# A change to a kernel

A Trainium2 kernel in Tile. Each change is traced through the code before it is run; then its result is given, and at the end why.

## The inputs

From the reference program:

~~~python
D_MODEL = 1024
BATCH = 1
SEQ = 512
DEPTH = 2
GRID_W = 64
CTX_LEN = 256
N_MOD = 6
N_BRANCH = 3
NORM_EPS = 1e-6
RNN_WIDTH = D_MODEL
RNN_BLOCKS = 16
RNN_BLOCK = RNN_WIDTH // RNN_BLOCKS
RNN_CONV = 4
RNN_PAD = (2, 1)
RNN_C = 8.0
ATTN_HEADS = 8
HEAD_DIM = 64
ATTN_WIDTH = ATTN_HEADS * 2 * HEAD_DIM
ROPE_PAIRS_AXIS = HEAD_DIM // 4
ROPE_BASE = 10000.0
Q_BLOCK = 128
CONV_WIDTH = D_MODEL
CONV_K = 31
CONV_PAD = ((CONV_K - 1) // 2, (CONV_K - 1) // 2)
D_FF = -(-8 * D_MODEL // (3 * 256)) * 256
OFF_RX = 0
OFF_K = OFF_RX + RNN_WIDTH
OFF_V = OFF_K + ATTN_WIDTH
CTX_COLS = OFF_V + ATTN_WIDTH
OFF_RG = CTX_COLS
OFF_Q = OFF_RG + RNN_WIDTH
OFF_CV = OFF_Q + ATTN_WIDTH
OFF_CG = OFF_CV + CONV_WIDTH
OFF_G = OFF_CG + CONV_WIDTH
IN_COLS = OFF_G + N_BRANCH * D_MODEL
kernel_name = 'hybrid_rglru_diffattn_conformer_dit'
~~~

The reference program's inputs, by name, type and shape:

~~~text
x: float32 [1, 512, 1024]
c: float32 [1, 1024]
ctx: float32 [1, 256, 1024]
c_ctx: float32 [1024]
w_mod: float32 [2, 1024, 6144]
b_mod: float32 [2, 6144]
g_norm1: float32 [2, 1024]
g_norm2: float32 [2, 1024]
w_in: float32 [2, 1024, 10240]
b_in: float32 [2, 10240]
rnn_conv_w: float32 [2, 4, 1024]
rnn_conv_b: float32 [2, 1024]
rnn_w_a: float32 [2, 2, 16, 64, 64]
rnn_b_a: float32 [2, 2, 1024]
rnn_w_x: float32 [2, 2, 16, 64, 64]
rnn_b_x: float32 [2, 2, 1024]
rnn_lambda: float32 [2, 2, 1024]
w_rnn_o: float32 [2, 1024, 1024]
lambda_qk: float32 [2, 4, 64]
g_subln: float32 [2, 128]
w_attn_o: float32 [2, 1024, 1024]
conv_dw_w: float32 [2, 31, 1024]
conv_dw_b: float32 [2, 1024]
conv_ln_g: float32 [2, 1024]
conv_ln_b: float32 [2, 1024]
w_conv_o: float32 [2, 1024, 1024]
w_out: float32 [2, 1024, 1024]
w_ffn_in: float32 [2, 1024, 5632]
w_ffn_out: float32 [2, 2816, 1024]
g_final: float32 [1024]
~~~

## The kernel

This version passes the check below.

~~~python
import math
from contextlib import ExitStack
import concourse.bass as bass
import concourse.tile as tile
from concourse import bass_utils, mybir
from concourse.masks import make_identity
from concourse._compat import with_exitstack
F32 = mybir.dt.float32
F32R = mybir.dt.float32r
AF = mybir.ActivationFunctionType
ALU = mybir.AluOpType
AX = mybir.AxisListType
PSUM = bass.MemoryType.PSUM
DRAM = bass.MemoryType.DRAM
P = 128
D = 1024
NB = D // P
S = 512
C = 256
TA = S + C
SEG = [(0, S), (S, C)]
DEPTH = 2
EPS = 1e-6
DFF = 2816
CK = 31
O_RX, O_K, O_V, O_RG, O_Q, O_CV, O_CG, O_G = [i * D for i in range(8)]
PG1, PG2, PBIN, PCB, PDB, PGF = 0, 8, 16, 96, 104, 112
PCW, PBA, PBX, PLM, PLG, PLB, PSL = 128, 160, 176, 192, 208, 216, 224
PDW, PBM = 256, 512
NP = 560
LEAD = 12
FILL = [[3, 3, 3, 3, 3, 3, 2, 2, 4, 2], [3, 3, 3, 3, 3, 3, 2, 2, 4, 2]]
FILL_RNN = [[0, 0, 0, 1, 1, 1, 1, 0], [0, 0, 0, 1, 1, 1, 1, 0]]
GELU = math.sqrt(2.0 / math.pi)
SH1, SC1, GA1, SH2, SC2, GA2 = range(6)
@with_exitstack
def kernel_body(ctx: ExitStack, tc: tile.TileContext, x, c, ctxt, c_ctx, w_mod, b_mod, g_norm1, g_norm2,
                       w_in, b_in, rnn_conv_w, rnn_conv_b, rnn_w_a, rnn_b_a, rnn_w_x, rnn_b_x, rnn_lambda, w_rnn_o,
                       lambda_qk, g_subln, w_attn_o, conv_dw_w, conv_dw_b, conv_ln_g, conv_ln_b, w_conv_o,
                       w_out, w_ffn_in, w_ffn_out, g_final, rope_c, rope_s, out, dbg=None):
    nc = tc.nc
    act, vec, pe, sy, gp = nc.scalar, nc.vector, nc.tensor, nc.sync, nc.gpsimd
    dbg = dbg or {}
    cp = ctx.enter_context(tc.tile_pool(name="cp", bufs=1))
    up = ctx.enter_context(tc.tile_pool(name="up", bufs=16))
    ap = ctx.enter_context(tc.tile_pool(name="ap", bufs=16))
    tp = ctx.enter_context(tc.tile_pool(name="tp", bufs=20))
    wp = ctx.enter_context(tc.tile_pool(name="wp", bufs=2))
    sp = ctx.enter_context(tc.tile_pool(name="sp", bufs=24))
    pp = ctx.enter_context(tc.tile_pool(name="pp", bufs=2, space=PSUM))
    dp = ctx.enter_context(tc.tile_pool(name="dp", bufs=1, space=DRAM))
    def ut():
        return up.tile([P, TA], F32R, tag="u", name="u")
    def at(dt=F32R):
        return ap.tile([P, TA], dt, tag="a", name="a")
    def tt(dt=F32):
        return tp.tile([P, 813], dt, tag="t", name="t")
    def ttr():
        return tt(F32R)
    def st(n=8):
        return sp.tile([P, 8], F32, tag="s", name="s")
    turn = [0]
    def sq():
        return pp.tile([P, 1024], F32, tag="sq", name="sq", bufs=2)
    def big():
        turn[0] = 0 if attn[0] else (turn[0] + 1) % 3
        return sq() if turn[0] else pp.tile([P, 1024], F32, tag="big", name="big", bufs=1)
    attn = [False]
    def small():
        return pp.tile([P, 512], F32, tag="small", name="small", bufs=2)
    def raw():
        return wp.tile([P, 1024], F32, tag="raw", name="raw", bufs=3)
    ident = cp.tile([P, P], F32, tag="ident", name="ident")
    make_identity(nc, ident)
    ones = cp.tile([P, P], F32, tag="ones", name="ones")
    gp.memset(ones, 1.0)
    meanv = cp.tile([P, 1], F32, tag="meanv", name="meanv")
    gp.memset(meanv, 1.0 / (32 * D))
    nmeanv = cp.tile([P, 1], F32, tag="nmeanv", name="nmeanv")
    gp.memset(nmeanv, -1.0 / (32 * D))
    epsv = cp.tile([P, 1], F32, tag="epsv", name="epsv")
    gp.memset(epsv, EPS)
    cosT = cp.tile([P, S], F32, tag="cosT", name="cosT")
    sinT = cp.tile([P, S], F32, tag="sinT", name="sinT")
    gws = [cp.tile([P, 4, P], F32, tag=f"gw{i}", name=f"gw{i}") for i in range(2)]
    for g in gws:
        gp.memset(g, 0.0)
    hres = [dp.tile([P, TA], F32, tag=f"hres{j}", name=f"hres{j}") for j in range(NB)]
    thg = [[dp.tile([P, TA], F32, tag=f"thg{r}_{j}", name=f"thg{r}_{j}") for j in range(NB)] for r in range(3)]
    vsp = [dp.tile([P, TA], F32, tag=f"vsp{j}", name=f"vsp{j}") for j in range(NB)]
    part = [dp.tile([P, TA], F32, tag=f"part{j}", name=f"part{j}") for j in range(NB)]
    sT = cp.tile([P, NB, 32], F32, tag="sT", name="sT")
    gp.memset(sT, 0.0)
    crow = raw()
    sy.dma_start(crow[0:8, 0:P], c.rearrange("o (b p) -> (o b) p", p=P))
    sy.dma_start(crow[8:16, 0:P], c_ctx.rearrange("(b p) -> b p", p=P))
    cps = small()
    pe.transpose(cps[:, 0:16], crow[0:16, 0:P], ident[0:16, 0:16])
    act.activation(sT[:, :, 0:2], cps[:, 0:16].rearrange("p (v b) -> p b v", v=2), AF.Silu)
    class L:
        pass
    def load_params(l):
        r = L()
        rt = raw()
        gp.memset(rt[:, 0:640], 0.0)
        def rows(g, r0, src, n):
            sy.dma_start(rt[r0:r0 + n, g * P:(g + 1) * P], src)
        def v1(a):
            return a.rearrange("(b p) -> b p", p=P)
        def v2(a):
            return a.rearrange("k (b p) -> (k b) p", p=P)
        rows(0, PG1, v1(g_norm1[l]), 8)
        rows(0, PG2, v1(g_norm2[l]), 8)
        rows(0, PBIN, v1(b_in[l]), 80)
        rows(0, PCB, v1(rnn_conv_b[l]), 8)
        rows(0, PDB, v1(conv_dw_b[l]), 8)
        rows(0, PGF, v1(g_final), 8)
        rows(1, PCW - P, v2(rnn_conv_w[l]), 32)
        rows(1, PBA - P, v2(rnn_b_a[l]), 16)
        rows(1, PBX - P, v2(rnn_b_x[l]), 16)
        rows(1, PLM - P, v2(rnn_lambda[l]), 16)
        rows(1, PLG - P, v1(conv_ln_g[l]), 8)
        rows(1, PLB - P, v1(conv_ln_b[l]), 8)
        rows(1, PSL - P, g_subln[l:l + 1], 1)
        dwr = v2(conv_dw_w[l])
        rows(2, 0, dwr[0:128], 128)
        rows(3, 0, dwr[128:248], 120)
        rows(4, 0, v1(b_mod[l]), 48)
        ps = big()
        for g in range(5):
            pe.transpose(ps[:, g * P:(g + 1) * P], rt[:, g * P:(g + 1) * P], ident)
        r.p = cp.tile([P, NP], F32, tag=f"par{l}", name=f"par{l}")
        vec.tensor_copy(r.p, ps[:, 0:NP])
        for c0, c1, f in ((PBIN + O_CG // P, PBIN + 80, 0.5), (PBA, PLM, 0.5), (PDW, PDW + 248, 0.5),
                          (PBIN + O_Q // P, PBIN + O_CV // P, 0.125)):
            vec.tensor_scalar_mul(r.p[:, c0:c1], r.p[:, c0:c1], f)
        lam_init = 0.8 - 0.6 * math.exp(-0.3 * l)
        r.sl = cp.tile([P, 1], F32, tag=f"sl{l}", name=f"sl{l}")
        vec.tensor_scalar_mul(r.sl, r.p[:, PSL:PSL + 1], 1.0 - lam_init)
        lm = r.p[:, PLM:PLM + 16]
        def t16(n):
            return cp.tile([P, 16], F32, tag=f"sf{n}", name=f"sf{n}")
        ab, w, z, z2, q = t16(0), t16(1), t16(2), t16(3), t16(4)
        act.activation(ab, lm, AF.Abs)
        act.activation(w, ab, AF.Exp, scale=-1.0)
        vec.tensor_scalar_add(z, w, 2.0)
        vec.reciprocal(z, z)
        vec.tensor_mul(z, z, w)
        vec.tensor_mul(z2, z, z)
        vec.tensor_scalar(q, z2, 1.0 / 17, 1.0 / 15, op0=ALU.mult, op1=ALU.add)
        for k in (13, 11, 9, 7, 5, 3):
            vec.tensor_mul(q, q, z2)
            vec.tensor_scalar_add(q, q, 1.0 / k)
        vec.tensor_mul(q, q, z2)
        vec.scalar_tensor_tensor(q, q, 1.0, z, op0=ALU.add, op1=ALU.mult)
        vec.tensor_scalar(w, lm, -1.0, 0.0, op0=ALU.mult, op1=ALU.max)
        vec.scalar_tensor_tensor(q, q, 2.0, w, op0=ALU.mult, op1=ALU.add)
        r.c2 = cp.tile([P, 16], F32, tag=f"c2{l}", name=f"c2{l}")
        r.c4 = cp.tile([P, 16], F32, tag=f"c4{l}", name=f"c4{l}")
        vec.tensor_scalar_mul(r.c2, q, -4.0)
        vec.tensor_scalar_mul(r.c4, q, -8.0)
        lq = raw()[:, 0:256]
        sy.dma_start(lq, lambda_qk[l:l + 1].rearrange("o a d -> o (a d)").to_broadcast([P, 256]))
        lpr = raw()[:, 0:P].rearrange("p (a d) -> p a d", a=2)
        l4 = lq.rearrange("p (a b d) -> p a b d", a=2, b=2)
        vec.tensor_mul(lpr, l4[:, :, 0, :], l4[:, :, 1, :])
        ls = st()
        vec.tensor_reduce(ls[:, 0:2], lpr, axis=AX.X, op=ALU.add)
        act.activation(ls[:, 0:2], ls[:, 0:2], AF.Exp)
        r.nl = cp.tile([P, 1], F32, tag=f"nl{l}", name=f"nl{l}")
        vec.tensor_sub(r.nl, ls[:, 1:2], ls[:, 0:1])
        vec.tensor_scalar_add(r.nl, r.nl, -lam_init)
        r.mod = cp.tile([P, 48, 2], F32, tag=f"mod{l}", name=f"mod{l}")
        r.A = [cp.tile([P, 8, 2], F32, tag=f"A{l}{i}", name=f"A{l}{i}") for i in range(2)]
        return r
    def mod_steps(l, r, ch):
        ps = small()
        for k in range(NB):
            rt = raw()
            sy.dma_start(rt, w_mod[l, k * P:(k + 1) * P, ch * D:(ch + 1) * D])
            for q in range(4):
                pe.matmul(ps[32 * q:32 * q + 32, 0:256], sT[:, k, :], rt[:, q * 256:(q + 1) * 256],
                          start=(k == 0), stop=(k == NB - 1))
            yield
        ev = tt()
        act.copy(ev[:, 0:256], ps[:, 0:256])
        ps2 = small()
        for h in range(2):
            pe.transpose(ps2[:, h * P:(h + 1) * P], ev[:, h * P:(h + 1) * P], ident)
        dst = r.mod[:, ch * 8:(ch + 1) * 8, :].rearrange("p (q h) v -> p h q v", h=2)
        src = ps2[:, 0:256].rearrange("p (h q r) -> p h q r", h=2, q=4)
        bm = r.p[:, PBM + ch * 8:PBM + (ch + 1) * 8].rearrange("p (q h) -> p h q", h=2)
        for v in range(2):
            vec.tensor_add(dst[:, :, :, v], src[:, :, :, v], bm)
        if ch in (SC1, SC2):
            i = 0 if ch == SC1 else 1
            g = r.p[:, (PG1, PG2)[i]:(PG1, PG2)[i] + 8]
            for v in range(2):
                vec.scalar_tensor_tensor(r.A[i][:, :, v], r.mod[:, ch * 8:(ch + 1) * 8, v], 1.0, g,
                                         op0=ALU.add, op1=ALU.mult)
    background = []
    def tick():
        while background:
            try:
                next(background[0])
                return
            except StopIteration:
                background.pop(0)
    def drain(g):
        while True:
            try:
                next(g)
            except StopIteration as e:
                return e.value
    def wload(w, r0, nk, c0):
        rt = raw()
        n = nk * P
        sy.dma_start(rt[:, 0:n].rearrange("p (k c) -> p k c", c=P),
                     w[r0:r0 + n, c0:c0 + P].rearrange("(k p) c -> p k c", p=P))
        return rt
    def wsplit(rt, nk, later=None):
        n = nk * P
        hi = wp.tile([P, 1024], F32R, tag="whi", name="whi")
        lo = wp.tile([P, 1024], F32R, tag="wlo", name="wlo")
        act.copy(hi[:, 0:n], rt[:, 0:n])
        if later is None:
            vec.tensor_sub(lo[:, 0:n], rt[:, 0:n], hi[:, 0:n].bitcast(F32))
        else:
            later.append(lambda: vec.tensor_sub(lo[:, 0:n], rt[:, 0:n], hi[:, 0:n].bitcast(F32)))
        return hi, lo
    def kstep(ps, x, hi, lo, k, nk, segs):
        ws = slice(k * P, (k + 1) * P)
        xh, xl = x
        for i, (a, b) in enumerate(((hi, xh), (hi, xl), (lo, xh))):
            for s0, n in segs:
                pe.matmul(ps[:, s0:s0 + n], a[:, ws], b[:, s0:s0 + n],
                          start=(k == 0 and i == 0), stop=(k == nk - 1 and i == 2))
    def gemm_steps(xs, w, r0, c0, segs):
        nk = len(xs)
        with tc.high_priority():
            hi, lo = wsplit(wload(w, r0, nk, c0), nk)
        ps = big()
        for k in range(nk):
            kstep(ps, xs[k], hi, lo, k, nk, segs)
            if k % 2 == 1 and k < nk - 1:
                yield 1
        tick()
        return ps
    def gemm(*args):
        return drain(gemm_steps(*args))
    def split(src, T, pool_tile, bias=0.0, scale=1.0):
        hi, lo = pool_tile(), pool_tile()
        if not isinstance(bias, float):
            act.activation(hi[:, 0:T], src, AF.Identity, bias=bias, scale=1.0)
            vec.scalar_tensor_tensor(lo[:, 0:T], src, bias, hi[:, 0:T].bitcast(F32), op0=ALU.add, op1=ALU.subtract)
        elif isinstance(scale, float) and scale == 1.0:
            act.copy(hi[:, 0:T], src)
            vec.tensor_sub(lo[:, 0:T], src, hi[:, 0:T].bitcast(F32))
        else:
            act.activation(hi[:, 0:T], src, AF.Identity, bias=0.0, scale=scale)
            vec.scalar_tensor_tensor(lo[:, 0:T], src, scale, hi[:, 0:T].bitcast(F32), op0=ALU.mult, op1=ALU.subtract)
        return hi, lo
    def colsum(fn, T, coef):
        segs = [s for s in SEG if s[0] < T]
        acc = big()
        for j in range(NB):
            b = fn(j)
            q = 32 * (j % 4)
            for s0, n in segs:
                pe.matmul(acc[q:q + 32, s0:s0 + n], ones[:, 0:32], b[:, s0:s0 + n], start=(j < 4), stop=(j >= 4))
        ev = tt()
        act.copy(ev[:, 0:T], acc[:, 0:T])
        ps = small()
        for b in range(T // P):
            pe.matmul(ps[:, b:b + 1], ev[:, b * P:(b + 1) * P], coef, start=True, stop=True)
        return ps[:, 0:T // P]
    def bcast(cols, T):
        ps = big()
        for b in range(T // P):
            dg = sp.tile([P, P], F32, tag="dg", name="dg", bufs=3)
            vec.tensor_scalar_mul(dg, ident, cols[:, b:b + 1])
            pe.matmul(ps[:, b * P:(b + 1) * P], ones, dg, start=True, stop=True)
        return ps
    def rstd_of(fn, T):
        ms = colsum(fn, T, meanv)
        n = T // P
        r = st()
        act.activation(r[:, 0:n], ms, AF.Sqrt, bias=epsv)
        r2 = st()
        vec.reciprocal(r2[:, 0:n], r[:, 0:n])
        return bcast(r2, T)
    def square(src, T):
        sq = tt()
        act.activation(sq[:, 0:T], src, AF.Square)
        return sq
    def norm_mod(h, T, r, i, segs):
        rs = rstd_of(lambda j: square(h[j][:, 0:T], T), T)
        sh = r.mod[:, (SH1, SH2)[i] * 8:(SH1, SH2)[i] * 8 + 8, :]
        us = []
        for j in range(NB):
            tmp = tt()
            hi, lo = ut(), ut()
            for v, (s0, n) in enumerate(segs):
                ss = slice(s0, s0 + n)
                vec.scalar_tensor_tensor(tmp[:, ss], h[j][:, ss], r.A[i][:, j, v:v + 1], rs[:, ss],
                                         op0=ALU.mult, op1=ALU.mult)
                act.activation(hi[:, ss], tmp[:, ss], AF.Identity, bias=sh[:, j, v:v + 1], scale=1.0)
                vec.scalar_tensor_tensor(lo[:, ss], tmp[:, ss], sh[:, j, v:v + 1], hi[:, ss].bitcast(F32),
                                         op0=ALU.add, op1=ALU.subtract)
            us.append((hi, lo))
        return us
    prm = [load_params(0)]
    h = [tt() for _ in range(NB)]
    for tb in range(6):
        xr = raw()
        sy.dma_start(xr, x[0, tb * P:(tb + 1) * P, :] if tb < 4 else ctxt[0, (tb - 4) * P:(tb - 3) * P, :])
        pst = big()
        for j in range(NB):
            pe.transpose(pst[:, j * P:(j + 1) * P], xr[:, j * P:(j + 1) * P], ident)
        for j in range(NB):
            if j < 4:
                act.copy(h[j][:, tb * P:(tb + 1) * P], pst[:, j * P:(j + 1) * P])
            else:
                vec.tensor_copy(h[j][:, tb * P:(tb + 1) * P], pst[:, j * P:(j + 1) * P])
    for j in range(NB):
        sy.dma_start(hres[j], h[j][:, 0:TA])
    drain(mod_steps(0, prm[0], 0))
    drain(mod_steps(0, prm[0], 1))
    sy.dma_start(cosT, rope_c)
    sy.dma_start(sinT, rope_s)
    for l in range(DEPTH):
        r = prm[l]
        co = l < DEPTH - 1
        T = TA if co else S
        segs = SEG if co else SEG[:1]
        def pb(off, b):
            i = PBIN + off // P + b
            return r.p[:, i:i + 1]
        def dump(name, ts, n):
            if name in dbg and l == dbg["l"]:
                for j, t in enumerate(ts):
                    o = t
                    if isinstance(t, tuple):
                        o = tt()
                        vec.tensor_add(o[:, 0:n], t[0][:, 0:n].bitcast(F32), t[1][:, 0:n].bitcast(F32))
                    sy.dma_start(dbg[name][j * P:(j + 1) * P, 0:n], o[:, 0:n])
        u = norm_mod(h, TA, r, 0, SEG)
        dump("u", u, TA)
        def gate_block(br, b):
            g = gemm(u, w_in[l], 0, O_G + br * D + b * P, segs)
            gs = tt()
            act.activation(gs[:, 0:T], g[:, 0:T], AF.Tanh, bias=pb(O_G + br * D, b), scale=0.5)
            sy.dma_start(thg[br][b][:, 0:T], gs[:, 0:T])
        def value_block(hd):
            v = gemm(u, w_in[l], 0, O_V + hd * P, SEG)
            vs = tt()
            act.activation(vs[:, 0:TA], v[:, 0:TA], AF.Identity, bias=pb(O_V, hd), scale=1.0)
            vt = big()
            for kb in range(6):
                pe.transpose(vt[:, kb * P:(kb + 1) * P], vs[:, kb * P:(kb + 1) * P], ident)
            vtm = tt()
            act.copy(vtm[:, 0:TA], vt[:, 0:TA])
            sy.dma_start(vsp[hd], vtm[:, 0:TA])
        fill = []
        for b in range(NB):
            fill += [(value_block, b), (gate_block, 2, b), (gate_block, 0, b)]
        fill += [(gate_block, 1, b) for b in range(NB)]
        def filler(q, n=1):
            for _ in range(n):
                if q:
                    f = q.pop(0)
                    f[0](*f[1:])
        if l == 0:
            background.extend(mod_steps(0, r, ch) for ch in (GA1, SH2, SC2, GA2))
        z = []
        for b in range(NB):
            cv = gemm(u, w_in[l], 0, O_CV + b * P, segs)
            cg = gemm(u, w_in[l], 0, O_CG + b * P, segs)
            cvs, th, zp = tt(), tt(), tt()
            act.activation(cvs[:, 0:T], cv[:, 0:T], AF.Identity, bias=pb(O_CV, b), scale=1.0)
            act.activation(th[:, 0:T], cg[:, 0:T], AF.Tanh, bias=pb(O_CG, b), scale=0.5)
            gp.memset(zp[:, 0:15], 0.0)
            gp.memset(zp[:, 527:542], 0.0)
            if co:
                gp.memset(zp[:, 798:813], 0.0)
            for s0, n in segs:
                d0 = 15 if s0 == 0 else 542
                vec.scalar_tensor_tensor(zp[:, d0:d0 + n], th[:, s0:s0 + n], 1.0, cvs[:, s0:s0 + n],
                                         op0=ALU.add, op1=ALU.mult)
            W = 783 if co else 512
            acc = tt()
            vec.tensor_scalar(acc[:, 0:W], zp[:, 0:W], r.p[:, PDW + b:PDW + b + 1], r.p[:, PDB + b:PDB + b + 1],
                              op0=ALU.mult, op1=ALU.add)
            for k in range(1, CK - 1):
                i = PDW + k * 8 + b
                vec.scalar_tensor_tensor(acc[:, 0:W], zp[:, k:k + W], r.p[:, i:i + 1], acc[:, 0:W],
                                         op0=ALU.mult, op1=ALU.add)
            k = CK - 1
            i = PDW + k * 8 + b
            zc = at(F32)
            for s0, n in segs:
                d0 = 0 if s0 == 0 else 527
                vec.scalar_tensor_tensor(zc[:, s0:s0 + n], zp[:, d0 + k:d0 + k + n], r.p[:, i:i + 1],
                                         acc[:, d0:d0 + n], op0=ALU.mult, op1=ALU.add)
            z.append(zc)
            filler(fill, FILL[l][b])
        ac, ar, aa, ms, held = [], [], [], [], []
        early, late, heads, todo = [], [], {}, []
        nq = T // P
        def wide():
            return pp.tile([P, 1024], F32, tag="big", name="big", bufs=1)
        def norm_lane():
            n = T // P
            acc, ev, mc, rs = [], [], st(), st()
            def add(j, src):
                q = 32 * (j % 4)
                if j == 0:
                    acc.append(wide())
                for s0, w in segs:
                    pe.matmul(acc[-1][q:q + 32, s0:s0 + w], ones[:, 0:32], src[:, s0:s0 + w],
                              start=(j < 4), stop=(j >= 4))
            def evac():
                ev.append(tt())
                act.copy(ev[-1][:, 0:T], acc[-1][:, 0:T])
            def turn(coef):
                acc.append(small())
                for b in range(n):
                    pe.matmul(acc[-1][:, b:b + 1], ev[-1][:, b * P:(b + 1) * P], coef, start=True, stop=True)
            def mean():
                act.copy(mc[:, 0:n], acc[-1][:, 0:n])
            def spread(cols):
                acc.append(wide())
                for b in range(n):
                    dg = sp.tile([P, P], F32, tag="dg", name="dg", bufs=3)
                    vec.tensor_scalar_mul(dg, ident, cols[:, b:b + 1])
                    pe.matmul(acc[-1][:, b * P:(b + 1) * P], ones, dg, start=True, stop=True)
            sqs = {}
            def center(j):
                vec.tensor_add(z[j][:, 0:T], z[j][:, 0:T], acc[-1][:, 0:T])
            def square_(j):
                sqs[j] = tt()
                act.activation(sqs[j][:, 0:T], z[j][:, 0:T], AF.Square)
            def root():
                act.activation(rs[:, 0:n], acc[-1][:, 0:n], AF.Sqrt, bias=epsv)
                vec.reciprocal(rs[:, 0:n], rs[:, 0:n])
            n1 = {}
            def silu(j):
                n1[j] = tt()
                vec.tensor_mul(n1[j][:, 0:T], z[j][:, 0:T], acc[-1][:, 0:T])
                act.activation(n1[j][:, 0:T], n1[j][:, 0:T], AF.Silu, bias=r.p[:, PLB + j:PLB + j + 1],
                               scale=r.p[:, PLG + j:PLG + j + 1])
            def parts(j):
                ac.append(split(n1.pop(j)[:, 0:T], T, at))
            head = [lambda j=j: add(j, z[j]) for j in range(NB - 1)]
            tail = [lambda: add(NB - 1, z[NB - 1]), None, evac, None, lambda: turn(nmeanv), None, mean, None,
                    lambda: spread(mc), None]
            tail += [lambda j=j: center(j) for j in range(NB)]
            for j in range(NB + 2):
                if j < NB:
                    tail.append(lambda j=j: square_(j))
                if j > 1:
                    tail.append(lambda j=j: add(j - 2, sqs.pop(j - 2)))
            tail += [None, evac, None, lambda: turn(meanv), None, root, None, None, None, lambda: spread(rs), None]
            for j in range(NB):
                tail += [lambda j=j: silu(j), lambda j=j: parts(j)]
            return head, tail
        class Block:
            pass
        blocks = {}
        def rx_job(b):
            k = blocks[b] = Block()
            k.gw = gws[b % 2]
            def start():
                for g, wsrc in ((0, rnn_w_a), (2, rnn_w_x)):
                    for e in range(2):
                        sy.dma_start(k.gw[64 * e:64 * e + 64, g:g + 2, 64 * e:64 * e + 64],
                                     wsrc[l, :, 2 * b + e].rearrange("d i o -> i d o"))
            def cw(i):
                return r.p[:, PCW + i * 8 + b:PCW + i * 8 + b + 1]
            def done(rx):
                xp = k.xp = tt()
                gp.memset(xp[:, 0:2], 0.0)
                gp.memset(xp[:, 514:516], 0.0)
                gp.memset(xp[:, 772:773], 0.0)
                act.activation(xp[:, 2:514], rx[:, 0:S], AF.Identity, bias=pb(O_RX, b), scale=1.0)
                act.activation(xp[:, 516:772], rx[:, S:TA], AF.Identity, bias=pb(O_RX, b), scale=1.0)
            def one():
                k.a0 = tt()
                vec.tensor_scalar(k.a0[:, 0:770], k.xp[:, 0:770], cw(0), r.p[:, PCB + b:PCB + b + 1],
                                  op0=ALU.mult, op1=ALU.add)
            def tap(i):
                vec.scalar_tensor_tensor(k.a0[:, 0:770], k.xp[:, i:770 + i], cw(i), k.a0[:, 0:770],
                                         op0=ALU.mult, op1=ALU.add)
            def last(s0, n):
                if s0 == 0:
                    k.xr = tt()
                d0 = 0 if s0 == 0 else 514
                vec.scalar_tensor_tensor(k.xr[:, s0:s0 + n], k.xp[:, d0 + 3:d0 + 3 + n], cw(3), k.a0[:, d0:d0 + n],
                                         op0=ALU.mult, op1=ALU.add)
                if s0:
                    del k.a0, k.xp
            def after(rx):
                done(rx)
                early.extend([one, lambda: tap(1), lambda: tap(2), lambda: last(*SEG[0]), lambda: last(*SEG[1])])
            return u, w_in[l], 0, O_RX + b * P, SEG, start, after
        def rg_job(b):
            k = blocks[b]
            def done(rg):
                k.ge = tt()
                act.activation(k.ge[:, 0:T], rg[:, 0:T], AF.Identity, bias=pb(O_RG, b), scale=1.0)
                early.extend([g1, g2, g3, g4, g5])
                late.extend(late_steps(b))
            def g1():
                k.gx = tt()
                vec.tensor_mul(k.gx[:, 0:T], k.ge[:, 0:T], k.ge[:, 0:T])
            def g2():
                vec.tensor_scalar(k.gx[:, 0:T], k.gx[:, 0:T], GELU * 0.044715, GELU, op0=ALU.mult, op1=ALU.add)
            def g3():
                vec.tensor_mul(k.gx[:, 0:T], k.gx[:, 0:T], k.ge[:, 0:T])
            def g4():
                act.activation(k.gx[:, 0:T], k.gx[:, 0:T], AF.Tanh)
            def g5():
                vec.scalar_tensor_tensor(k.ge[:, 0:T], k.gx[:, 0:T], 1.0, k.ge[:, 0:T], op0=ALU.add, op1=ALU.mult)
                del k.gx
            return u, w_in[l], 0, O_RG + b * P, segs, None, done
        def late_steps(b):
            k = blocks[b]
            k.th, k.ti, k.al, k.tl = [None] * 2, [None] * 2, [None] * 2, [None] * 2
            A = slice(0, TA)
            def gate(g):
                k.ps = wide()
                for s0, n in SEG:
                    pe.matmul(k.ps[:, s0:s0 + n], k.gw[:, g, :], k.xr[:, s0:s0 + n], start=True, stop=True)
            def bend(to, d, base):
                to[d] = tt()
                hb = r.p[:, base + d * 8 + b:base + d * 8 + b + 1]
                act.activation(to[d][:, A], k.ps[:, A], AF.Tanh, bias=hb, scale=0.5)
                del k.ps
            def t_log(d):
                c2 = r.c2[:, d * 8 + b:d * 8 + b + 1]
                k.tl[d] = tt()
                act.activation(k.tl[d][:, A], k.th[d][:, A], AF.Tanh, bias=c2, scale=c2)
            def decay(d):
                c2 = r.c2[:, d * 8 + b:d * 8 + b + 1]
                k.al[d] = tt()
                act.activation(k.al[d][:, A], k.th[d][:, A], AF.Exp, bias=c2, scale=c2)
            def decay2(d):
                c4 = r.c4[:, d * 8 + b:d * 8 + b + 1]
                act.activation(k.th[d][:, A], k.th[d][:, A], AF.Exp, bias=c4, scale=c4)
            def t_in(d):
                vec.scalar_tensor_tensor(k.ti[d][:, A], k.ti[d][:, A], 1.0, k.xr[:, A], op0=ALU.add, op1=ALU.mult)
                if d:
                    del k.xr
            def expm1(d):
                vec.scalar_tensor_tensor(k.tl[d][:, A], k.th[d][:, A], 1.0, k.tl[d][:, A], op0=ALU.add, op1=ALU.mult)
                k.th[d] = None
            def root(d):
                act.activation(k.tl[d][:, A], k.tl[d][:, A], AF.Sqrt, scale=-0.25)
            def b_in_(d):
                vec.tensor_mul(k.ti[d][:, A], k.ti[d][:, A], k.tl[d][:, A])
            def scan(d, ctx_part):
                hh, al, ti = k.tl[d], k.al[d], k.ti[d]
                s0, n = SEG[1 if ctx_part else 0]
                sl = slice(s0, s0 + n)
                if d == 0:
                    init = 0.0 if ctx_part else hh[:, TA - 1:TA]
                    vec.tensor_tensor_scan(hh[:, sl], al[:, sl], ti[:, sl], init, op0=ALU.mult, op1=ALU.add)
                else:
                    init = 0.0 if ctx_part else hh[:, S:S + 1]
                    vec.tensor_tensor_scan(hh[:, sl][:, ::-1], al[:, sl][:, ::-1], ti[:, sl][:, ::-1], init,
                                           op0=ALU.mult, op1=ALU.add)
                if not ctx_part:
                    k.al[d] = k.ti[d] = None
            def join():
                vec.tensor_add(k.tl[0][:, 0:T], k.tl[0][:, 0:T], k.tl[1][:, 0:T])
                k.tl[1] = None
            def gated():
                o = k.tl[0]
                vec.scalar_tensor_tensor(o[:, 0:T], o[:, 0:T], 0.5, k.ge[:, 0:T], op0=ALU.mult, op1=ALU.mult)
                del k.ge
            def out():
                if b < 2:
                    held.append(k)
                else:
                    parts(k)
            res = []
            for d in range(2):
                res += [lambda d=d: gate(d), lambda d=d: bend(k.th, d, PBA), None,
                        lambda d=d: gate(2 + d), lambda d=d: bend(k.ti, d, PBX),
                        lambda d=d: t_log(d), lambda d=d: decay(d), lambda d=d: decay2(d),
                        lambda d=d: t_in(d), lambda d=d: expm1(d)]
            res += [lambda: root(0), lambda: root(1)]
            for d in range(2):
                res += [lambda d=d: b_in_(d), lambda d=d: scan(d, True), lambda d=d: scan(d, False)]
            return res + [join, gated, out]
        def parts(k):
            ar.append(split(k.tl[0][:, 0:T], T, at))
            k.tl[0] = None
        def c_job(b):
            ld = []
            def start():
                ld.append(tt())
                sy.dma_start(ld[0][:, 0:T], thg[2][b][:, 0:T])
            def done(ps):
                g = ld.pop()
                vec.scalar_tensor_tensor(g[:, 0:T], g[:, 0:T], 1.0, ps[:, 0:T], op0=ALU.add, op1=ALU.mult)
                sy.dma_start(part[b][:, 0:T], g[:, 0:T])
                if b == NB - 1:
                    while held:
                        parts(held.pop(0))
            return ac, w_conv_o[l], 0, b * P, segs, start, done
        def r_job(b):
            ld = []
            def start():
                for src in (thg[0][b], part[b]):
                    t = tt()
                    sy.dma_start(t[:, 0:T], src[:, 0:T])
                    ld.append(t)
            def done(ps):
                g, pr = ld
                vec.scalar_tensor_tensor(g[:, 0:T], g[:, 0:T], 1.0, ps[:, 0:T], op0=ALU.add, op1=ALU.mult)
                vec.tensor_add(g[:, 0:T], g[:, 0:T], pr[:, 0:T])
                sy.dma_start(part[b][:, 0:T], g[:, 0:T])
                ld.clear()
            return ar, w_rnn_o[l], 0, b * P, segs, start, done
        def gate_job(br, b):
            def done(ps):
                gs = tt()
                act.activation(gs[:, 0:T], ps[:, 0:T], AF.Tanh, bias=pb(O_G + br * D, b), scale=0.5)
                sy.dma_start(thg[br][b][:, 0:T], gs[:, 0:T])
            return u, w_in[l], 0, O_G + br * D + b * P, segs, None, done
        def value_job(hd):
            def done(v):
                vs = tt()
                act.activation(vs[:, 0:TA], v[:, 0:TA], AF.Identity, bias=pb(O_V, hd), scale=1.0)
                def turn():
                    vt = wide()
                    for kb in range(6):
                        pe.transpose(vt[:, kb * P:(kb + 1) * P], vs[:, kb * P:(kb + 1) * P], ident)
                    vtm = tt()
                    act.copy(vtm[:, 0:TA], vt[:, 0:TA])
                    sy.dma_start(vsp[hd], vtm[:, 0:TA])
                early.extend([None, None, turn])
            return u, w_in[l], 0, O_V + hd * P, SEG, None, done
        def fill_jobs(n):
            res = []
            for _ in range(min(n, len(fill))):
                f = fill.pop(0)
                res.append(value_job(f[1]) if f[0] is value_block else gate_job(*f[1:]))
            return res
        def flush(n):
            stage = None
            while todo and n > 0 and stage in (None, todo[0][1]):
                _, stage, f = todo.pop(0)
                f()
                n -= 1
        def rope_split(hd, t, n):
            sw, hi, lo = tt(), ttr(), ttr()
            def swap(q):
                act.copy(sw[32 * q:32 * q + 32, 0:S], t[32 * (q ^ 1):32 * (q ^ 1) + 32, 0:S])
            todo.extend((hd, s, f) for s, f in [
                (0, lambda: swap(0)), (0, lambda: swap(1)), (0, lambda: swap(2)), (0, lambda: swap(3)),
                (1, lambda: vec.tensor_mul(t[:, 0:S], t[:, 0:S], cosT)),
                (1, lambda: vec.tensor_mul(sw[:, 0:S], sw[:, 0:S], sinT)),
                (1, lambda: vec.tensor_add(t[:, 0:S], t[:, 0:S], sw[:, 0:S])),
                (2, lambda: act.copy(hi[:, 0:n], t[:, 0:n])),
                (3, lambda: vec.tensor_sub(lo[:, 0:n], t[:, 0:n], hi[:, 0:n].bitcast(F32)))])
            return hi, lo
        def q_job(hd):
            def done(ps):
                qs = tt()
                act.activation(qs[:, 0:T], ps[:, 0:T], AF.Identity, bias=pb(O_Q, hd), scale=0.125)
                heads[hd] = [rope_split(hd, qs, T)]
            return u, w_in[l], 0, O_Q + hd * P, segs, None, done
        def k_job(hd):
            def done(ps):
                ks = tt()
                act.activation(ks[:, 0:TA], ps[:, 0:TA], AF.Identity, bias=pb(O_K, hd), scale=1.0)
                heads[hd].append(rope_split(hd, ks, TA))
            return u, w_in[l], 0, O_K + hd * P, SEG, None, done
        def product_stream(jobs):
            raws, ws = {}, {}
            def load(i):
                if i < len(jobs) and i not in raws:
                    raws[i] = wload(*jobs[i][1:2], jobs[i][2], NB, jobs[i][3])
            def prep(i):
                if i < len(jobs) and i not in ws:
                    load(i)
                    ws[i] = wsplit(raws[i], NB, los)
            los = []
            prep(0)
            los.pop()()
            load(1)
            load(2)
            for i, (xs, w, r0, c0, sg, start, done) in enumerate(jobs):
                if i in marks:
                    marks[i]()
                if start:
                    start()
                hi, lo = ws[i]
                ps = big() if i >= first else sq()
                nk = NB
                for k in range(nk):
                    while len(xs) <= k:
                        pop(norm or late)
                    kstep(ps, xs[k], hi, lo, k, nk, sg)
                    if k == 2:
                        prep(i + 1)
                        load(i + 3)
                    if k == 4 and los:
                        los.pop()()
                    if k == nk - 1:
                        done(ps)
                    yield 1
        def scores(hd, qt):
            qhl, khl = heads[hd][0:2]
            ksegs = SEG if qt < 4 else SEG[1:]
            k0 = ksegs[0][0]
            kw = TA - k0
            sps = [sq(), sq()]
            qsl = slice(qt * P, (qt + 1) * P)
            for s0, n in ksegs:
                for i, (qq, kk) in enumerate(((0, 0), (0, 1), (1, 0))):
                    for m in range(2):
                        mr = slice(64 * m, 64 * m + 64)
                        pe.matmul(sps[m][:, s0:s0 + n], qhl[qq][mr, qsl], khl[kk][mr, s0:s0 + n],
                                  start=(i == 0), stop=(i == 2))
            mx, sm, f = st(), st(), st()
            es = [tt(), tt()]
            def expo(m):
                act.activation(es[m][:, 0:kw], sps[m][:, k0:TA], AF.Exp, bias=mx[:, m:m + 1],
                               accum_out=sm[:, m:m + 1])
            def combine():
                vec.reciprocal(f[:, 0:2], sm[:, 0:2])
                vec.scalar_tensor_tensor(f[:, 2:3], f[:, 1:2], sm[:, 0:1], r.nl, op0=ALU.mult, op1=ALU.mult)
                vec.scalar_tensor_tensor(es[0][:, 0:kw], es[1][:, 0:kw], f[:, 2:3], es[0][:, 0:kw],
                                         op0=ALU.mult, op1=ALU.add)
            for m in range(2):
                vec.tensor_reduce(mx[:, m:m + 1], sps[m][:, k0:TA], axis=AX.X, op=ALU.max, negate=True)
            expo(0)
            return es[0], f, kw, lambda: expo(1), combine
        def turn_weights(w, kw, between):
            wt = tt()
            for g0 in range(0, kw, S):
                n = min(S, kw - g0)
                tps = small()
                for i in range(0, n, P):
                    pe.transpose(tps[:, i:i + P], w[:, g0 + i:g0 + i + P], ident)
                act.copy(wt[:, g0:g0 + n], tps[:, 0:n])
                if g0 == 0:
                    between()
            return wt
        def mix(hd, qt, wt, f, kw):
            vtm, osb, ssq = heads[hd][2:5]
            nk = kw // P
            ops = small()
            for i in range(nk):
                vb = 6 - nk + i
                pe.matmul(ops[:, 0:P], wt[:, i * P:(i + 1) * P], vtm[:, vb * P:(vb + 1) * P],
                          start=(i == 0), stop=(i == nk - 1))
            oq = osb[:, qt * P:(qt + 1) * P]
            vec.tensor_scalar_mul(oq, ops[:, 0:P], f[:, 0:1])
            jk = sp.tile([P, P], F32, tag="dg", name="jk", bufs=3)
            act.activation(jk, oq, AF.Square, accum_out=ssq[:, qt:qt + 1])
        def head_norm(hd):
            osb, ssq = heads[hd][3:5]
            ms2, rr, t1 = st(), st(), st()
            ss = slice(0, nq)
            def one():
                vec.tensor_scalar(ms2[:, ss], ssq[:, ss], 1.0 / P, EPS, op0=ALU.mult, op1=ALU.add)
            def two():
                act.activation(rr[:, ss], ms2[:, ss], AF.Ln)
                act.activation(rr[:, ss], rr[:, ss], AF.Exp, scale=-0.5)
            def three():
                vec.tensor_mul(t1[:, ss], rr[:, ss], rr[:, ss])
                vec.scalar_tensor_tensor(t1[:, ss], t1[:, ss], -0.5, ms2[:, ss], op0=ALU.mult, op1=ALU.mult)
                vec.scalar_tensor_tensor(rr[:, ss], t1[:, ss], 1.5, rr[:, ss], op0=ALU.add, op1=ALU.mult)
                for qt in range(nq):
                    oq = osb[:, qt * P:(qt + 1) * P]
                    gp.tensor_scalar_mul(oq, oq, rr[:, qt:qt + 1])
            return [one, two, three, lambda: head_out(hd)]
        def head_out(hd):
            osb = heads[hd][3]
            hi, lo = at(), at()
            for g0, gn in ((0, 4), (4, 2)):
                if g0 >= nq:
                    break
                ot = small()
                for i in range(gn):
                    pe.transpose(ot[:, i * P:(i + 1) * P], osb[:, (g0 + i) * P:(g0 + i + 1) * P], ident)
                sl = slice(g0 * P, (g0 + gn) * P)
                act.activation(hi[:, sl], ot[:, 0:gn * P], AF.Identity, bias=0.0, scale=r.sl)
                vec.scalar_tensor_tensor(lo[:, sl], ot[:, 0:gn * P], r.sl, hi[:, sl].bitcast(F32),
                                         op0=ALU.mult, op1=ALU.subtract)
            aa.append((hi, lo))
        tiles = [(hd, qt) for hd in range(NB) for qt in range(nq)]
        n_conv, n_norm = FILL[l][NB:]
        jobs, marks, due_late = fill_jobs(n_conv), {}, []
        with_norm = len(jobs)
        jobs += [rx_job(0), rg_job(0)] + fill_jobs(n_norm) + [rx_job(1), rg_job(1)]
        due_late.append(len(jobs))
        jobs += [c_job(b) for b in range(NB)]
        due_late.append(len(jobs))
        for b in range(2, NB):
            jobs += [rx_job(b), rg_job(b)]
            due_late.append(len(jobs))
            jobs += fill_jobs(FILL_RNN[l][b])
        jobs += [q_job(0), k_job(0)]
        first = len(jobs)
        due_late.append(first)
        jobs += [r_job(b) for b in range(NB)]
        for hd in range(1, NB):
            jobs += [q_job(hd), k_job(hd)]
        jobs += fill_jobs(len(fill))
        n_steps = 8 * len(jobs)
        due, at_step = [], 8.0 * first
        for hd, qt in tiles:
            share = 16 / nq if co is False else (1.75 if qt < 4 else 4.5)
            if hd == 0:
                share *= 5
            due.append((at_step + 0.3 * share + LEAD, at_step + share + LEAD))
            at_step += share
        due.append((n_steps, n_steps))
        side = product_stream(jobs)
        done_steps = 0
        def fill_to(n):
            nonlocal done_steps
            while done_steps + 0.5 < n and next(side, None) is not None:
                done_steps += 1
        def nothing():
            pass
        def pop(lane):
            f = lane.pop(0)
            if f is not None:
                f()
        with tc.manual_schedule(engines={mybir.EngineType.PE, mybir.EngineType.Activation, mybir.EngineType.DVE}):
            norm_head, norm = norm_lane()
            while norm_head:
                pop(norm_head)
            while done_steps < 8 * first:
                fill_to(done_steps + 1)
                if early:
                    pop(early)
                if done_steps > 8 * with_norm and norm:
                    pop(norm)
                elif late and done_steps > 8 * with_norm:
                    end = min(8 * d for d in due_late + [n_steps] if 8 * d > done_steps)
                    for _ in range(-(-len(late) // (end - done_steps))):
                        pop(late)
                flush(1)
            while early:
                pop(early)
            while late:
                pop(late)
            dump("zc", ac, T)
            dump("ar", ar, T)
            attn[0] = True
            fill_to(8 * first + LEAD)
            while todo:
                flush(9)
            before, after = None, []
            for i, it in enumerate(tiles + [None]):
                cur, expo1, combine = None, nothing, nothing
                if it is not None:
                    hd, qt = it
                    if qt == 0:
                        while len(heads.get(hd, ())) < 2:
                            fill_to(done_steps + 1)
                        while todo and todo[0][0] <= hd:
                            flush(1)
                        vtm = tt()
                        sy.dma_start(vtm[:, 0:TA], vsp[hd])
                        heads[hd] += [vtm, tt(), st()]
                    if i in (0, 1):
                        act.preload_act_table_set("natural_log_exp_and_others")
                    w, f, kw, expo1, combine = scores(hd, qt)
                    cur = (it, w, f, kw)
                    flush(2)
                fill_to(due[i][0])
                if before is None:
                    expo1()
                    combine()
                else:
                    (bh, bq), w, f, kw = before
                    wt = turn_weights(w, kw, expo1)
                    combine()
                    if after:
                        after.pop(0)()
                    flush(2)
                    fill_to(due[i][1])
                    mix(bh, bq, wt, f, kw)
                    if after:
                        after.pop(0)()
                    if bq == nq - 1:
                        after = head_norm(bh)
                        after.pop(0)()
                    flush(2)
                before = cur
            fill_to(n_steps)
            while todo:
                flush(9)
            while after:
                after.pop(0)()
        attn[0] = False
        dump("aa", aa, T)
        def project_steps(ys, w, br, stage):
            for b in range(NB):
                g = tt()
                sy.dma_start(g[:, 0:T], thg[br][b][:, 0:T])
                if stage > 0:
                    pr = tt()
                    sy.dma_start(pr[:, 0:T], part[b][:, 0:T])
                ps = yield from gemm_steps(ys, w, 0, b * P, segs)
                o = g
                vec.scalar_tensor_tensor(o[:, 0:T], g[:, 0:T], 1.0, ps[:, 0:T], op0=ALU.add, op1=ALU.mult)
                if stage > 0:
                    vec.tensor_add(o[:, 0:T], o[:, 0:T], pr[:, 0:T])
                if stage < 2:
                    sy.dma_start(part[b][:, 0:T], o[:, 0:T])
                else:
                    ms.append(split(o[:, 0:T], T, ut, scale=0.5))
                yield 1
        drain(project_steps(aa, w_attn_o[l], 1, 2))
        def resid(dst, ps, old, ga, j):
            for v, (s0, n) in enumerate(segs):
                ss = slice(s0, s0 + n)
                vec.scalar_tensor_tensor(dst[:, ss], ps[:, ss], r.mod[:, ga * 8 + j, v:v + 1], old[:, ss],
                                         op0=ALU.mult, op1=ALU.add)
        h = []
        for j in range(NB):
            hj = tt()
            sy.dma_start(hj[:, 0:T], hres[j][:, 0:T])
            ps = gemm(ms, w_out[l], 0, j * P, segs)
            resid(hj, ps, hj, GA1, j)
            h.append(hj)
        dump("h1", h, T)
        u = norm_mod(h, T, r, 1, segs)
        parts = [(0, 8), (8, 7), (15, 7)]
        if l == 0:
            prm.append(load_params(1))
            background.extend(mod_steps(1, prm[1], ch) for ch in range(6))
        def ffn_in(f):
            g = gemm(u, w_ffn_in[l], 0, f * P, segs)
            p = gemm(u, w_ffn_in[l], 0, DFF + f * P, segs)
            s = tt()
            act.activation(s[:, 0:T], g[:, 0:T], AF.Silu)
            vec.tensor_mul(s[:, 0:T], p[:, 0:T], s[:, 0:T])
            return s
        pend = []
        for pi, (f0, fn) in enumerate(parts):
            fs = [split(s[:, 0:T], T, at) for s in pend]
            for f in range(f0 + len(pend), f0 + fn):
                fs.append(split(ffn_in(f)[:, 0:T], T, at))
            pend = [ffn_in(f0 + fn)] if pi < 2 else []
            for j in range(NB):
                ps = gemm(fs, w_ffn_out[l], f0 * P, j * P, segs)
                resid(h[j], ps, h[j], GA2, j)
                if co and pi == 2:
                    sy.dma_start(hres[j][:, 0:T], h[j][:, 0:T])
        while background:
            tick()
        dump("h2", h, T)
    rs = rstd_of(lambda j: square(h[j][:, 0:S], S), S)
    for j in range(NB):
        y = tt()
        vec.scalar_tensor_tensor(y[:, 0:S], h[j][:, 0:S], prm[0].p[:, PGF + j:PGF + j + 1], rs[:, 0:S],
                                 op0=ALU.mult, op1=ALU.mult)
        ps = small()
        for tb in range(4):
            pe.transpose(ps[:, tb * P:(tb + 1) * P], y[:, tb * P:(tb + 1) * P], ident)
        o = tt()
        act.copy(o[:, 0:S], ps[:, 0:S])
        sy.dma_start(out[0, :, j * P:(j + 1) * P].rearrange("(b p) c -> p b c", p=P),
                     o[:, 0:S].rearrange("p (b c) -> p b c", c=P))
_INS = ['x', 'c', 'ctx', 'c_ctx', 'w_mod', 'b_mod', 'g_norm1', 'g_norm2', 'w_in', 'b_in', 'rnn_conv_w', 'rnn_conv_b',
        'rnn_w_a', 'rnn_b_a', 'rnn_w_x', 'rnn_b_x', 'rnn_lambda', 'w_rnn_o', 'lambda_qk', 'g_subln', 'w_attn_o',
        'conv_dw_w', 'conv_dw_b', 'conv_ln_g', 'conv_ln_b', 'w_conv_o', 'w_out', 'w_ffn_in', 'w_ffn_out', 'g_final']
_OUTS = [((1, S, D), 'float32')]
def rope_tables():
    import numpy as np
    f = np.float32
    r = np.repeat(np.arange(S // 64, dtype=f), 64)
    col = np.tile(np.arange(64, dtype=f), S // 64)
    inv = np.power(f(10000.0), -np.arange(16, dtype=f) / f(16)).astype(f)
    ang = np.concatenate([r[:, None] * inv, col[:, None] * inv], axis=-1)
    cs, sn = np.cos(ang).astype(f).T, np.sin(ang).astype(f).T
    return (np.ascontiguousarray(np.concatenate([cs] * 4)), np.ascontiguousarray(np.concatenate([-sn, sn, -sn, sn])))
def kernel(**inputs):
    import numpy as _np
    import concourse.bacc as _bacc
    import concourse.tile as _tile
    from concourse import mybir as _mybir
    from concourse.bass_utils import run_bass_kernel_spmd as _run
    nc = _bacc.Bacc("TRN2", target_bir_lowering=False, num_devices=1)
    arrays, args = {}, []
    consts = dict(zip(('rope_c', 'rope_s'), rope_tables()))
    for name in _INS + ['rope_c', 'rope_s']:
        a = _np.ascontiguousarray(consts[name] if name in consts else inputs[name])
        arrays[f"in_{name}_dram"] = a
        args.append(nc.dram_tensor(f"in_{name}_dram", a.shape, _mybir.dt.from_np(a.dtype), kind="ExternalInput").ap())
    for i, (shape, dtype) in enumerate(_OUTS):
        dt = _mybir.dt.from_np(_np.dtype(dtype))
        args.append(nc.dram_tensor(f"out_{i}_dram", shape, dt, kind="ExternalOutput").ap())
    with _tile.TileContext(nc, schedule_with_timeline_sim=True) as tc:
        kernel_body(tc, *args)
    r = _run(nc, [arrays], core_ids=[0])
    got = tuple(r.results[0][f"out_{i}_dram"] for i in range(len(_OUTS)))
    return got[0]
~~~

## The check

Each version is built for the chip and then run in the instruction-level simulator with its race detector on. The run must end, and the outputs must be finite and agree with the reference within bounds. A version can fail by a data race, a semaphore race, a deadlock, NaN or inf, wrong values, a read of memory that it has not written, or a refusal by the build. The simulator fills memory that was never written with NaN and refuses most reads of bytes that still belong to an earlier tile. Tile gives a tile its slot at its first write; tiles of one tag take their slots in the order in which the code first writes them, while other ready work may be reordered; a deadlock over slots is found when the kernel is built.

## Change 1, to the kernel above

~~~diff
--- before.py
+++ after.py
@@ -29,7 +29,7 @@
 PDW, PBM = 256, 512
 NP = 560
 LEAD = 12
-FILL = [[3, 3, 3, 3, 3, 3, 2, 2, 4, 2], [3, 3, 3, 3, 3, 3, 2, 2, 4, 2]]
+FILL = [[3, 3, 3, 3, 2, 2, 2, 2, 3, 5], [3, 3, 3, 3, 2, 2, 2, 2, 3, 5]]
 FILL_RNN = [[0, 0, 0, 1, 1, 1, 1, 0], [0, 0, 0, 1, 1, 1, 1, 0]]
 GELU = math.sqrt(2.0 / math.pi)
 SH1, SC1, GA1, SH2, SC2, GA2 = range(6)
@@ -405,7 +405,7 @@
             z.append(zc)
             filler(fill, FILL[l][b])
         ac, ar, aa, ms, held = [], [], [], [], []
-        early, late, heads, todo = [], [], {}, []
+        early, late, heads, todo, c_done = [], [], {}, [], [0]
         nq = T // P
         def wide():
             return pp.tile([P, 1024], F32, tag="big", name="big", bufs=1)
@@ -444,9 +444,10 @@
                 act.activation(rs[:, 0:n], acc[-1][:, 0:n], AF.Sqrt, bias=epsv)
                 vec.reciprocal(rs[:, 0:n], rs[:, 0:n])
             n1 = {}
-            def silu(j):
+            def scaled(j):
                 n1[j] = tt()
                 vec.tensor_mul(n1[j][:, 0:T], z[j][:, 0:T], acc[-1][:, 0:T])
+            def silu(j):
                 act.activation(n1[j][:, 0:T], n1[j][:, 0:T], AF.Silu, bias=r.p[:, PLB + j:PLB + j + 1],
                                scale=r.p[:, PLG + j:PLG + j + 1])
             def parts(j):
@@ -461,8 +462,13 @@
                 if j > 1:
                     tail.append(lambda j=j: add(j - 2, sqs.pop(j - 2)))
             tail += [None, evac, None, lambda: turn(meanv), None, root, None, None, None, lambda: spread(rs), None]
-            for j in range(NB):
-                tail += [lambda j=j: silu(j), lambda j=j: parts(j)]
+            for j in range(NB + 2):
+                if j < NB:
+                    tail.append(lambda j=j: scaled(j))
+                if 0 < j <= NB:
+                    tail.append(lambda j=j: silu(j - 1))
+                if j > 1:
+                    tail.append(lambda j=j: parts(j - 2))
             return head, tail
         class Block:
             pass
@@ -578,11 +584,10 @@
                 o = k.tl[0]
                 vec.scalar_tensor_tensor(o[:, 0:T], o[:, 0:T], 0.5, k.ge[:, 0:T], op0=ALU.mult, op1=ALU.mult)
                 del k.ge
-            def out():
-                if b < 2:
+                if c_done[0] < NB:
                     held.append(k)
                 else:
-                    parts(k)
+                    early.extend([None, None, None, lambda: parts(k)])
             res = []
             for d in range(2):
                 res += [lambda d=d: gate(d), lambda d=d: bend(k.th, d, PBA), None,
@@ -592,7 +597,7 @@
             res += [lambda: root(0), lambda: root(1)]
             for d in range(2):
                 res += [lambda d=d: b_in_(d), lambda d=d: scan(d, True), lambda d=d: scan(d, False)]
-            return res + [join, gated, out]
+            return res + [join, gated]
         def parts(k):
             ar.append(split(k.tl[0][:, 0:T], T, at))
             k.tl[0] = None
@@ -605,7 +610,8 @@
                 g = ld.pop()
                 vec.scalar_tensor_tensor(g[:, 0:T], g[:, 0:T], 1.0, ps[:, 0:T], op0=ALU.add, op1=ALU.mult)
                 sy.dma_start(part[b][:, 0:T], g[:, 0:T])
-                if b == NB - 1:
+                c_done[0] += 1
+                if c_done[0] == NB:
                     while held:
                         parts(held.pop(0))
             return ac, w_conv_o[l], 0, b * P, segs, start, done
~~~

### Trace

1. The diff in order.
   - `FILL`: counts of fill blocks run inline, as convolution-phase jobs (entry 8) and as norm-phase jobs (entry 9). This touches which of `value_block`/`gate_block` become jobs, and so the PSUM tags `big` and `sq`.
   - `c_done = [0]`: a Python counter.
   - `silu` is split into `scaled` (VectorE, reads the `spread` PSUM tile) and `silu` (ScalarE). Tag `t` in `tp`.
   - `norm` tail: `scaled`, `silu`, `parts` staggered by one index each.
   - `out` is merged into `gated`. `held` is chosen by `c_done`, otherwise `parts(k)` goes to `early` behind three `None`.
   - `c_job.done` increments `c_done` and releases `held` at 8.

2. Fill totals. `fill` holds 8·3 + 8 = 32 entries: indices 3b, 3b+1, 3b+2 are value b, gate 2 b, gate 0 b; indices 24 to 31 are gate 1. The old row is 22 inline + 4 + 2 + 4 from `FILL_RNN` = 32. The new row is 3·4 + 2·4 = 20 inline, + 3 + 5 + 4 = 32. The totals agree and nothing is left for the closing `fill_jobs(len(fill))`.

3. Which entries moved. Old inline indices 0 to 21 end with index 21, value 7, so every value head ran inline through `value_block` and no `value_job` was ever made. New inline indices 0 to 19 end with gate 2 of block 6. The convolution jobs are then index 20 (gate 0, 6), index 21 (value 7) and index 22 (gate 2, 7). The norm jobs are gate 0 7 and gate 1 0 to 3. `value_job(7)` is therefore newly exercised, as job 1 of the stream, in both layers. `thg[2][7]` and `thg[0][7]` are still stored before `c_job(7)` and `r_job(7)` load them.

4. What `value_job(7)` touches. Its product sits in `sq`, since `ps = big() if i >= first else sq()` and `first` is far beyond 1. `done` copies to `vs` and runs `early.extend([None, None, turn])`. `turn` runs `vt = wide()`, which is `pp.tile(..., tag="big", bufs=1)`: one slot of two banks. The question is who holds that slot at that moment.

5. Slot `big`, by hand. Before any product, `while norm_head: pop(norm_head)` runs `add(0)` to `add(6)`. At j = 0, `acc.append(wide())` takes the only `big` slot, first written by the ones-matmul of `z[0]`. Remaining accessors of that tile are `add(NB - 1, z[NB - 1])` and `evac`, the first and third entries of `tail`. Release follows `act.copy(ev[-1][:, 0:T], acc[-1][:, 0:T])`.

6. When the tail runs. The loop pops `norm` only if `done_steps > 8 * with_norm`, and `with_norm = len(jobs)` after three convolution jobs, so the threshold is 24. `add(7)` is popped first at step 25, `evac` at step 27. The other route, `while len(xs) <= k: pop(norm or late)`, needs a short `xs`. Jobs 0 to 2 use `u`, which has 8 pairs, so it does not fire.

7. When `turn` runs. Job 1 covers steps 9 to 16, and its `done` is called at k = 7, in step 16, before the yield. The same iteration pops the first `None` at 16, the second at 17, and `turn` at 18. `early` is otherwise empty, because gate jobs add nothing to it. Step 18 precedes step 25, so the six transposes into `vt` are written ahead of `add(7)` on TensorE.

8. Can the wait resolve? `vt`'s first write needs the `big` slot, which is released only after `evac` on ScalarE. `evac` reads `acc` after `add(7)`, a TensorE matmul coming after those transposes. The region is under `tc.manual_schedule` with `EngineType.PE`, `Activation` and `DVE`, so TensorE and ScalarE follow the written order. The transposes wait for `evac`, `evac` waits for `add(7)`, and `add(7)` stands behind the transposes. ScalarE has the same knot: `turn`'s `act.copy(vtm...)` is written before `evac`. The Trainium skill states that TensorE matmuls start and complete in program order, only weight loads being pulled ahead, so the hardware would not free it either. The cycle closes on one slot.

9. Could another slot serve? `big` has `bufs=1` at every call, in `big()` and `wide()` alike, and `sq` is a separate tag. The old row had only gate jobs here, whose results use `sq` and no `wide()`, so the accumulator could sit open through the phase. That protection is absent for `value_job`.

10. Norm stagger. `scaled(j)` creates `n1[j]`, `silu(j - 1)` reads the tile made one round earlier, and `parts(j - 2)` pops the one finished two rounds earlier. At j = 0 only `scaled(0)` runs; at j = 4 `scaled(4)`, `silu(3)`, `parts(2)`; at j = 9 only `parts(7)`. All eight are covered, in order, and `acc[-1]` remains the `spread(rs)` tile. At most three `n1` tiles are live.

11. `c_done` and the deferred split. Blocks whose `gated` runs before eight `c_job` completions go to `held`, released by the last `done`; later ones queue `parts(k)`. For block 7, `late` has 10·2 + 2 + 6 + 2 = 30 entries over 16 steps, at most two per step, gone by the sixteenth iteration. The queued split is reached in the step loop or by `while early`, before any `r_job`. `g5` enters `early` earlier than `parts(k)`, so `k.ge` is ready. The name `parts` is rebound to a list only later in the layer and redefined in the next, so the call is sound.

12. Weighing. The staggered tail and the deferred split close. The new fill row places a transposing value head inside the interval in which the norm accumulator owns the single `big` slot; the order is fixed by step counts 18 against 25 and holds on every schedule that keeps the manual order. The forecast is a slot deadlock found while building, in layer 0 already.

Verdict before the run: it deadlocks (chance of passing: 4 in 100).

### Result

The version deadlocked.

~~~text
DeadlockException: Deadlock detected!
Tile raw_3534 (needed by I-3535, InstDMACopy from kernel.py::218) is waiting for a slot of tag 'raw' (without tag= or offset=, a tile's tag is its name) of pool 'wp' (bufs=3); all of that tag's slots are held by raw_3345, raw_3403, raw_3470.
Tile big_3451 (needed by I-3452, InstMatmult from kernel.py::645) is waiting for a slot of tag 'big' (without tag= or offset=, a tile's tag is its name) of pool 'pp' (bufs=1); all of that tag's slots are held by big_3298.
If the tiles on a line above must be live at the same time, raise bufs= for their tag or give some of them another tag.
  line 1010, in kernel: with _tile.TileContext(nc, schedule_with_timeline_sim=True) as tc:
~~~

## Trying a fix

Steps 5 to 8 found it: `big_3451` (I-3452) is likely `vt`, and `big_3298` the open norm accumulator; `raw_3534` likely queues behind that stall. `vt` needs PSUM outside `big` before `evac`: `sq()` supplies it, keeping the new `FILL` row.

~~~diff
--- before.py
+++ after.py
@@ -641,5 +641,5 @@
                 act.activation(vs[:, 0:TA], v[:, 0:TA], AF.Identity, bias=pb(O_V, hd), scale=1.0)
                 def turn():
-                    vt = wide()
+                    vt = sq()
                     for kb in range(6):
                         pe.transpose(vt[:, kb * P:(kb + 1) * P], vs[:, kb * P:(kb + 1) * P], ident)
~~~

At step 18 one `sq` slot holds job 2's product; job 1's is released by the earlier copy into `vs`, so `vt` fits and frees at `vtm`. The accumulator keeps `big`. The unmasked part is the 69-entry norm tail, steps 25 to 93, followed by 15 late entries at each of steps 94 and 95. Their working tiles stay below the 20 of tag `t`, and `ac` has eight pairs before step 97, so passing is likely. Chance of passing: 88 in 100.

The patched version passed the check.

The pass confirms that value head 7's turn can run while the accumulator stays in `big`; it does not single out the 15-entry lumps or the count of 20 tiles, and the patched version was not run on a chip. The patch cures the fault for the check. It keeps the whole change; for the turn, `vt` occupies one of two `sq` slots that the products use. No other printed job needs this.

## Why change 1 failed

The rule that decides it: on an engine kept in written order, the first write of a new tile of a one-slot tag must not stand ahead of an instruction of that engine that the open tile of that tag still needs for its release. It comes from `bufs=1` in `wide()` and from `tc.manual_schedule`. Before the change, 22 inline blocks put every value head through `value_block`, before the accumulator opened.

On a chip. The build stops while the instructions are being ordered, so no program exists and nothing reaches a chip.

The trace in hindsight. Steps 2 to 8 decided it, and their recounts hold: 20 + 3 + 5 + 4 = 32, and `with_norm` is 3. Step 11 gives a wrong reason for `k.ge`: `parts(k)` does not read it. `gated` reads and deletes it, so what matters is that `g5` is popped from `early` before `gated` is popped from `late`, which the step counts give. Step 10 is wrong in one detail: `parts(j - 2)` pops a tile that `scaled` made two rounds earlier but that `silu` finished only one round earlier, and the order is still right. By the numbering of the fix's hunk, line 645 of the message is the transpose into `vt`. The trace did not foresee the `raw` line, which is likely downstream. The patched version keeps the staggered tail and the deferred split and passes, which agrees with the conclusions of steps 10 and 11.

To carry over. When a schedule table moves work from inline code into a job stream, list which job kinds newly appear there. For each tag that they take, check under a manual order whether tiles held open across those steps can fill all of its slots; with `bufs=1` a single open tile does.
